# A change to a kernel

A Trainium2 kernel in raw Bass. Each change is traced through the code before it is run; then its result is given, and at the end why.

## The inputs

From the reference program:

~~~python
D_MODEL = 1024
BATCH = 1
SEQ = 256
DEPTH = 2
D_FF = 2816
HEAD_DIM_A = 64
N_HEADS_A = 8
N_KV_HEADS_A = 2
GROUP_A = N_HEADS_A // N_KV_HEADS_A
WINDOW = 128
BLOCK = 128
N_HEADS_B = 8
Q_LORA_RANK = 256
KV_LORA_RANK = 128
QK_NOPE_DIM = 64
QK_ROPE_DIM = 32
QK_DIM_B = QK_NOPE_DIM + QK_ROPE_DIM
V_DIM_B = 64
ROPE_BASE = 10000.0
WIDTH_A = N_HEADS_A * HEAD_DIM_A
WIDTH_B = N_HEADS_B * V_DIM_B
IN_SPLITS = (WIDTH_A, N_KV_HEADS_A * HEAD_DIM_A, N_KV_HEADS_A * HEAD_DIM_A,
             Q_LORA_RANK, KV_LORA_RANK, QK_ROPE_DIM, D_MODEL, D_MODEL)
IN_WIDTH = sum(IN_SPLITS)
IN_OFFSETS = tuple(int(o) for o in np.cumsum(IN_SPLITS)[:-1])
EPS = 1e-6
NEG = -1e30
kernel_name = "hybrid_swa_sink_mla_gated_macaron"
_drawn_inputs = setup_inputs
def setup_inputs(seed: int = 0) -> dict:
    key = jax.random.key(seed)
    ks = iter(jax.random.split(key, 32))
    L = DEPTH
    def w(shape, fan_in):
        return jax.random.normal(next(ks), shape, jnp.float32) * fan_in ** -0.5
    def gain(shape):
        return 1.0 + 0.02 * jax.random.normal(next(ks), shape, jnp.float32)
    x = jax.random.normal(next(ks), (BATCH, SEQ, D_MODEL), jnp.float32)
    start = jax.random.randint(next(ks), (BATCH, 1), 0, 4096, dtype=jnp.int32)
    positions = start + jnp.arange(SEQ, dtype=jnp.int32)[None, :]
    return {
        "x": x,
        "positions": positions,
        "ffn1_norm": gain((L, D_MODEL)),
        "ffn1_w_gate": w((L, D_MODEL, D_FF), D_MODEL),
        "ffn1_w_up": w((L, D_MODEL, D_FF), D_MODEL),
        "ffn1_w_down": w((L, D_FF, D_MODEL), D_FF),
        "mix_norm": gain((L, D_MODEL)),
        "w_in": w((L, D_MODEL, IN_WIDTH), D_MODEL),
        "swa_q_norm": gain((L, HEAD_DIM_A)),
        "swa_k_norm": gain((L, HEAD_DIM_A)),
        "swa_sinks": 0.5 * jax.random.normal(next(ks), (L, N_HEADS_A), jnp.float32),
        "mla_q_lora_norm": gain((L, Q_LORA_RANK)),
        "mla_w_uq": w((L, Q_LORA_RANK, N_HEADS_B * QK_DIM_B), Q_LORA_RANK),
        "mla_kv_lora_norm": gain((L, KV_LORA_RANK)),
        "mla_w_ukv": w((L, KV_LORA_RANK, N_HEADS_B * (QK_NOPE_DIM + V_DIM_B)), KV_LORA_RANK),
        "mla_q_norm": gain((L, QK_DIM_B)),
        "mla_k_norm": gain((L, QK_DIM_B)),
        "w_branch_a": w((L, WIDTH_A, D_MODEL), WIDTH_A),
        "w_branch_b": w((L, WIDTH_B, D_MODEL), WIDTH_B),
        "w_out": w((L, D_MODEL, D_MODEL), D_MODEL),
        "ffn2_norm": gain((L, D_MODEL)),
        "ffn2_w_gate": w((L, D_MODEL, D_FF), D_MODEL),
        "ffn2_w_up": w((L, D_MODEL, D_FF), D_MODEL),
        "ffn2_w_down": w((L, D_FF, D_MODEL), D_FF),
    }
def setup_inputs(seed=0):
    import zlib
    import numpy as np
    out = dict(_drawn_inputs(seed))
    spreads = {}
    factors = {'ffn1_norm': 4.458,
     'mix_norm': 6.258,
     'swa_q_norm': 8.0,
     'swa_k_norm': 8.0,
     'swa_sinks': 22.968,
     'mla_q_lora_norm': 8.0,
     'mla_kv_lora_norm': 8.0,
     'mla_q_norm': 8.0,
     'mla_k_norm': 8.0,
     'ffn2_norm': 5.159}
    for name, (base, spread) in spreads.items():
        noise = np.random.default_rng([zlib.crc32(name.encode()), seed]).standard_normal(out[name].shape)
        drawn = base * np.exp(spread * noise) if base else spread * noise
        out[name] = __import__('jax').numpy.asarray(drawn.astype(out[name].dtype))
    for name, factor in factors.items():
        out[name] = (out[name] * factor).astype(out[name].dtype)
    return out
~~~

## The kernel

This version passes the check below. Parts that the changes do not touch are left out, as marked.

~~~python
from contextlib import ExitStack
import numpy as np
import concourse.bass as bass
from concourse import mybir
F32 = mybir.dt.float32
F32R = mybir.dt.float32r
I32 = mybir.dt.int32
ALU = mybir.AluOpType
ACT = mybir.ActivationFunctionType
AX = mybir.AxisListType.X
P = 128
D_MODEL, SEQ, DEPTH, D_FF = 1024, 256, 2, 2816
TT = SEQ // P
KC = D_MODEL // P
HALF = 512
HA, DA, GA = 8, 64, 4
HB, NOPE, ROPE, VB = 8, 64, 32, 64
QKB = NOPE + ROPE
QRANK, KVRANK = 256, 128
EPS = 1e-6
NEG = -1e30
SCALE_A = DA ** -0.5
SCALE_B = float(np.float32(QKB ** -0.5))
FB = D_FF // P
GU_COLS = 2 * KC * P
DN_COLS = D_MODEL
PROJ_COLS = 512 + 128 + 128 + QRANK + KVRANK + ROPE
Q0, K0, V0, CQ0, CKV0, KR0 = 0, 512, 640, 768, 1024, 1152
UQ_COLS = HB * QKB
UKV_COLS = HB * (NOPE + VB)
MIX = ([("gate", 0)] + [("proj", k) for k in range(KC)] + [("gate", j) for j in range(1, 4)]
# ... lines 32 to 35 left out
MIX_SLOTS = 3
MIX_COLS = {"proj": PROJ_COLS, "gate": GU_COLS, "uq": UQ_COLS, "ukv": UKV_COLS, "branch": GU_COLS, "out": GU_COLS}
MIX0 = FB
FFN2_0 = FB + len(MIX)
BLOCKS = 2 * FB + len(MIX)
def at_block(kind, j):
    return MIX0 + MIX.index((kind, j))
assert FB % 2 == 0 and len(MIX) % MIX_SLOTS == 0
GATE_BANK = (0, 2, 0, 2, 3, 2, 3, 2)
A_ORDER, A_BANK = (0, 4, 1, 5, 2, 6, 3, 7), (4, 5, 6, 7, 4, 5, 6, 7)
Q_BANK, K_BANK, K_ORDER = (4, 5, 6, 7), (0, 1, 3, 7), (3, 0, 1, 2)
X_BANK = (2, 3, 4, 6, 5, 7, 2, 3)
RS_BANK = (5, 2, 5)
PROJ_GROUPS = ((0, 384), (384, 768), (768, PROJ_COLS))
PROJ_BANK = ((4, 5, 1), (6, 7, 3))
RS_STEPS = 2
A_GAIN = [SCALE_A * 2.0 ** (8.0 * (h + 1) / HA) for h in range(HA)]
TWO_PI = 2 * np.pi
TWO_PI_PARTS = (6.28125, float(np.float32(TWO_PI - 6.28125) // 2 ** -20 * 2 ** -20), 0.0)
TWO_PI_PARTS = TWO_PI_PARTS[:2] + (float(np.float32(TWO_PI - TWO_PI_PARTS[0] - TWO_PI_PARTS[1])),)
HALF_PI = float(np.float32(np.pi / 2))
PI_IN = 3.1415925
ROUND = 1.5 * 2.0 ** 23
TAB_STEPS = 7 + 2 * 11
V_STEPS = 18
SEGS = 3
class Signal:
    def __init__(self, sem, per_layer, first=0):
        self.sem, self.per_layer, self.first = sem, per_layer, first
    def at(self, layer, k):
        return layer * self.per_layer + (k + 1 + self.first)
def build(nc, x_in, pos_in, cols_in, rows_in, w_ffn, w_proj, w_gate, w_uq, w_ukv, w_branch, w_out,
          masks_in, freq_in, out):
    with ExitStack() as ctx:
        def sb(name, shape, dt=F32):
            return ctx.enter_context(nc.sbuf_tensor(name, shape, dt))
        def signal(name, per_layer, first=0):
            return Signal(ctx.enter_context(nc.semaphore(name)), per_layer, first)
# ... lines 74 to 76 left out
        raw_gu, wh_gu, wl_gu = ([w[:, i * GU_COLS:(i + 1) * GU_COLS] for i in range(2)] for w in (w_raw, w_hi, w_lo))
# ... lines 78 to 94 left out
        kTA = sb("kTA", [P, SEQ])
        qkB_PT = sb("qkB_PT", [P, 2 * TT * HB * QKB])
        qB = qkB_PT[:, 0:TT * HB * QKB].rearrange("p (t n) -> p t n", t=TT)
        kB = qkB_PT[:, TT * HB * QKB:].rearrange("p (t n) -> p t n", t=TT)
        PT = qkB_PT[:, :].rearrange("p (h n) -> p h n", h=HB)
        qTB = sb("qTB", [QKB, HB, SEQ])
        kTB = sb("kTB", [QKB, HB, SEQ])
        S = sb("S", [P, HB, SEGS * P])
        folded = S[:, :, :].rearrange("p h n -> p (h n)")[:, 4 * HALF:6 * HALF].rearrange("p (b s n) -> p b s n", b=2, s=2)
        oTh = sb("oTh", [P, 8, SEQ], F32R)
        oTl = sb("oTl", [P, 8, SEQ], F32R)
        SG = sb("SG", [P, KC, 2 * SEQ])
        ident = sb("ident", [P, P])
        maskA = sb("maskA", [P, SEGS * P])
        maskB = sb("maskB", [P, SEGS * P])
        negdist = maskA
        posk_i = sb("posk_i", [P, SEQ], I32)
        posk = S[:, 0, 0:SEQ]
        posq_i = sb("posq_i", [P, TT], I32)
        posq = sb("posq", [P, TT])
        turn = sb("turn", [P, 2, TT * 16])
        trig = sb("trig", [P, 2, TT, 16])
        cols = sb("cols", [P, 7 + 3 * KC])
        rows = sb("rows", [P, 2 * ROPE + HA])
        cg = sb("cg", [P, 2, TT, ROPE])
# ... lines 120 to 141 left out
        ps = ctx.enter_context(nc.psum_tensor("ps", [P, 8, HALF], F32))
        raw_gu_in = [signal(f"raw_gu_in{i}", 16 * FB) for i in range(2)]
# ... lines 144 to 148 left out
        lo_gu = signal("lo_gu", BLOCKS, 2)
# ... lines 150 to 165 left out
        g_low = signal("g_low", 2 * FB)
        u_low = signal("u_low", 2 * FB)
        gate_sum = signal("gate_sum", 2 * FB)
        up_sum = signal("up_sum", 2 * FB)
        silu_done = signal("silu_done", 2 * FB)
        prod_done = signal("prod_done", 2 * FB)
        a_hi = signal("a_hi", 2 * FB)
        a_lo = signal("a_lo", 2 * FB)
        acc_done = signal("acc_done", 3 * 3)
        small_in = signal("small_in", 16)
        rows_in_done = signal("rows_in_done", 16)
        x_in_done = [signal(f"x_in_done{h}", 0) for h in range(2)]
        start_in = [signal(f"start_in{i}", 0) for i in range(4)]
        start_hi = signal("start_hi", 0)
        start_lo = signal("start_lo", 0)
        third_hi = signal("third_hi", 0)
        ident_in = signal("ident_in", 0)
        table_in = signal("table_in", 0)
        tab = signal("tab", 0)
        trig_done = signal("trig_done", 1)
        half_set = signal("half_set", 0)
        silu_ready = signal("silu_ready", 0)
        out_done = signal("out_done", 0)
        proj_act = signal("proj_act", 6)
        tanh_done = signal("tanh_done", KC)
# ... lines 191 to 227 left out
        def pt_copied(l, br, h):
            sig = (pt_act, pt_dve)[(br + h // 4) % 2]
            return sig.sem, sig.at(l, br * 4 + h % 4)
# ... lines 231 to 239 left out
        def start_cols(i):
            c = (i % 2) * KC * P + (i // 2) * HALF
            return slice(c, c + HALF)
        block = ctx.enter_context(nc.Block())
        @block.sync
        def _(sp):
            sp.dma_start(ident[:, :], masks_in[0, :, 0:P]).then_inc(ident_in.sem, 16)
            x_tokens = x_in.rearrange("b (t p) d -> p (b t) d", p=P)
            def load_x(h):
                part = slice(h * HALF, (h + 1) * HALF)
                sp.dma_start(x[:, :, part], x_tokens[:, :, part]).then_inc(x_in_done[h].sem, 16)
            def load_piece(i):
                sem = start_in[i].sem if i < 3 else raw_gu_in[0].sem
                sp.dma_start(raw_gu[0][:, start_cols(i)], w_ffn[0, :, start_cols(i)]).then_inc(sem, 16)
            load_x(0)
            load_piece(0)
            load_x(1)
            load_piece(1)
            load_piece(2)
            load_piece(3)
            for s, sem in enumerate((start_in[3].sem, raw_gu_in[1].sem)):
                part = slice(s * KC * P, (s + 1) * KC * P)
                sp.dma_start(raw_gu[1][:, part], w_ffn[1, :, part]).then_inc(sem, 16)
            def load_mix(l, k):
                kind, j = MIX[k]
# ... lines 265 to 267 left out
                if k < 2:
                    sp.wait_ge(lo_gu.sem, lo_gu.at(l, FB - 2 + k))
                elif k == 2:
                    sp.wait_ge(lo_d.sem, lo_d.at(l, FB - 1))
                else:
                    sp.wait_ge(lo_gu.sem, lo_gu.at(l, MIX0 + k - MIX_SLOTS))
                sp.dma_start(mix_raw[k % MIX_SLOTS][:, 0:MIX_COLS[kind]], src[l * count + j])\
                  .then_inc(mix_in[k % MIX_SLOTS].sem, 16)
            def load_small(l):
                sp.dma_start(cols[:, :], cols_in[l]).then_inc(small_in.sem, 16)
                sp.dma_start(rows[:, :], rows_in[l:l + 1, :].to_broadcast([P, 2 * ROPE + HA])).then_inc(rows_in_done.sem, 16)
            def load_gu(row, b):
                sp.dma_start(raw_gu[b], w_ffn[row, :, 0:GU_COLS]).then_inc(raw_gu_in[b].sem, 16)
            def load_d(row, b):
                sp.dma_start(raw_d[b], w_ffn[row, :, GU_COLS:]).then_inc(raw_d_in[b].sem, 16)
            def load_ffn_first(l, w):
                for b in range(2):
                    if w == 1:
                        sp.wait_ge(lo_gu.sem, lo_gu.at(l, MIX0 + OUT + 1 + b))
                    elif l > 0:
                        sp.wait_ge(lo_gu.sem, lo_gu.at(l - 1, FFN2_0 + FB - 2 + b))
                    if l + w > 0:
                        load_gu((2 * l + w) * FB + b, b)
                if l == 0 and w == 0:
                    load_d(0, 0)
                    sp.wait_ge(lo_gu.sem, lo_gu.at(0, 0))
                    load_gu(2, 0)
                    load_d(1, 1)
                    return
                for b in range(2):
                    if w == 1:
                        sp.wait_ge(lo_gu.sem, lo_gu.at(l, MIX0 + OUT + 3))
                    else:
                        sp.wait_ge(lo_d.sem, lo_d.at(l - 1, 2 * FB - 2 + b))
                    load_d((2 * l + w) * FB + b, b)
            def load_ffn_rest(l, w):
                o0 = (0, FFN2_0)[w]
                first = 0
                if l == 0 and w == 0:
                    first = 1
                    sp.wait_ge(lo_gu.sem, lo_gu.at(0, 1))
                    load_gu(3, 1)
                    sp.wait_ge(lo_d.sem, lo_d.at(0, 0))
# ... lines 311 to 313 left out
                with sp.Fori(first, FB // 2 - 1) as i:
                    for b in range(2):
                        row = sp.snap(i * 2 + ((2 * l + w) * FB + b + 2))
                        sp.wait_ge(lo_gu.sem, i * 2 + lo_gu.at(l, o0 + b))
                        load_gu(row, b)
                        sp.wait_ge(lo_d.sem, i * 2 + lo_d.at(l, w * FB + b))
# ... lines 320 to 329 left out
                    load_small(l + 1)
            for i in range(2 * TT):
                t, half = i % 2, slice(i // 2 * HALF, (i // 2 + 1) * HALF)
                sp.wait_ge(x_done.sem, x_done.at(DEPTH - 1, 4 * TT + i))
                sp.dma_start(out[0, t * P:(t + 1) * P, half], x[:, t, half]).then_inc(out_done.sem, 16)
            sp.wait_ge(out_done.sem, 16 * 2 * TT)
            sp.wait_ge(small_in.sem, small_in.per_layer * DEPTH)
            sp.wait_ge(rows_in_done.sem, rows_in_done.per_layer * DEPTH)
        @block.gpsimd
        def _(pool):
            for s in (gu_used, d_used, lo_gu, lo_d):
                pool.sem_inc(s.sem, s.first)
            pool.memset(minus_half[:, :], -0.5).then_inc(half_set.sem, 1)
            pool.wait_ge(half_set.sem, 1)
            for h in range(2):
                pool.wait_ge(x_in_done[h].sem, 16)
                pool.sem_inc(x_done.sem, TT)
            step = [0]
            def then(ins):
                step[0] += 1
                ins.then_inc(tab.sem, 1)
                pool.wait_ge(tab.sem, step[0])
            def inverse_rms(l, n):
                done = [0]
                def then_rs(ins):
                    ins.then_inc(rs_done.sem, 1)
                    pool.wait_ge(rs_done.sem, rs_done.at(l, n * RS_STEPS + done[0]))
                    done[0] += 1
                pool.wait_ge(ms_var.sem, ms_var.at(l, n))
                then_rs(pool.tensor_tensor(rs[:, :], rs_step[:, 1, :], minus_half[:, 0:TT], ALU.pow))
                then_rs(pool.tensor_scalar(half_rs[:, :], rs[:, :], 0.5, None, ALU.mult))
# ... lines 361 to 407 left out
        def _(act):
# ... lines 409 to 413 left out
            for l in range(DEPTH):
                def split_mix(k):
                    m, ncols = k % MIX_SLOTS, MIX_COLS[MIX[k][0]]
                    act.wait_ge(mix_in[m].sem, l * mix_in[m].per_layer + 16 * (k // MIX_SLOTS + 1))
                    if k < 2:
                        act.wait_ge(gu_used.sem, gu_used.at(l, MIX0 + k - 2))
                    elif k == 2:
                        act.wait_ge(d_used.sem, d_used.at(l, FB - 1))
                    else:
                        act.wait_ge(gu_used.sem, gu_used.at(l, MIX0 + k - MIX_SLOTS))
                    act.activation(mix_hi[m][:, 0:ncols], mix_raw[m][:, 0:ncols], ACT.Copy).then_inc(hi_gu.sem, 1)
                def split_gu(n, i2, e):
                    b = e % 2
                    act.wait_ge(raw_gu_in[b].sem, i2 * 8 + n * (8 * FB) + 16 * (e // 2 + 1))
                    if e >= 2:
                        act.wait_ge(gu_used.sem, i2 + gu_used.at(n // 2, (0, FFN2_0)[n % 2] + e - 2))
                    elif n % 2:
                        act.wait_ge(gu_used.sem, gu_used.at(n // 2, MIX0 + OUT + 1 + e))
                    elif n > 0:
                        act.wait_ge(gu_used.sem, gu_used.at(n // 2 - 1, FFN2_0 + FB - 2 + e))
                    act.activation(wh_gu[b], raw_gu[b], ACT.Copy).then_inc(hi_gu.sem, 1)
                def start_high(i):
                    act.wait_ge(start_in[i].sem if i < 3 else raw_gu_in[0].sem, 16)
                    act.activation(wh_gu[0][:, start_cols(i)], raw_gu[0][:, start_cols(i)], ACT.Copy)\
                       .then_inc(start_hi.sem if i < 3 else hi_gu.sem, 1)
                def third_high(half):
                    part = slice(half * KC * P, (half + 1) * KC * P)
                    act.wait_ge(raw_gu_in[0].sem, 16 * 2)
                    act.wait_ge(gu_used.sem, gu_used.at(0, 0))
                    act.activation(wh_gu[0][:, part], raw_gu[0][:, part], ACT.Copy)\
                       .then_inc((third_hi, hi_gu)[half].sem, 1)
                def split_d(n, i2, e):
                    b = e % 2
                    act.wait_ge(raw_d_in[b].sem, i2 * 8 + n * (8 * FB) + 16 * (e // 2 + 1))
                    if e == 0 and n % 2:
                        act.wait_ge(gu_used.sem, gu_used.at(n // 2, MIX0 + OUT + 3))
                    else:
                        act.wait_ge(d_used.sem, i2 + (n * FB + e + 1))
                    act.activation(wh_d[b], raw_d[b], ACT.Copy).then_inc(hi_d.sem, 1)
                def gate_low(n, i2, e):
                    b = e % 2
                    act.wait_ge(gate_ps.sem, i2 + (n * FB + e + 1))
                    act.activation(folded[:, b, 0, :], ps[:, 2 * b, SEQ:2 * SEQ], ACT.Copy).then_inc(g_low.sem, 1)
                def gate_silu(n, i2, e):
                    b = e % 2
                    act.wait_ge(z_done.sem, i2 + (n * FB + e + 1))
                    act.activation(silu[:, b, :], silu[:, b, :], ACT.Silu).then_inc(silu_done.sem, 1)
                def up_low(n, i2, e):
                    b = e % 2
                    act.wait_ge(gu_used.sem, i2 + gu_used.at(n // 2, (0, FFN2_0)[n % 2] + e))
                    act.activation(folded[:, b, 1, :], ps[:, 2 * b + 1, SEQ:2 * SEQ], ACT.Copy).then_inc(u_low.sem, 1)
                def prod_high(n, i2, e):
                    b = e % 2
                    act.wait_ge(prod_done.sem, i2 + (n * FB + e + 1))
                    act.activation(aTh[:, b, :], prod[:, b, :], ACT.Copy).then_inc(a_hi.sem, 1)
                def squares(n, h, tokens=range(TT)):
                    for t in tokens:
                        act.wait_ge(x_done.sem, x_done.at(l, 4 * n + h * TT + t - 2 * TT))
                        act.activation(SG[:, 2 * t + h, :], x[:, t, h * HALF:(h + 1) * HALF], ACT.Square,
                                       accum_out=ss[:, 2 * t + h:2 * t + h + 1]).then_inc(ss_done.sem, 1)
                def columns_high(n, part=range(KC)):
                    act.wait_ge(small_in.sem, small_in.per_layer * (l + 1))
                    for c in part:
                        act.wait_ge(ht_ps.sem, ht_ps.at(l, KC * n + c))
                        act.activation(hTh[:, c, :], ps[:, X_BANK[c], c // 6 * SEQ:(c // 6 + 1) * SEQ], ACT.Copy,
                                       scale=cols[:, 7 + n * KC + c:8 + n * KC + c]).then_inc(ht_hi.sem, 1)
                def norm(n):
                    squares(n, 0)
                    columns_high(n)
                    squares(n, 1, (0,))
                def load_table(func):
                    act.activation(scrap[:, 0:1], scrap[:, 1:2], func)
                def spread_rs(n):
                    act.wait_ge(rsb_ps.sem, rsb_ps.at(l, n))
                    act.activation(rsB[:, :], ps[:, RS_BANK[n], 0:SEQ], ACT.Copy).then_inc(rsb_done.sem, 1)
                def ffn(w, split_following):
                    n = 2 * l + w
                    split_d(n, 0, 0)
                    load_table(ACT.Silu)
                    spread_rs(2 * w)
                    gate_low(n, 0, 0)
                    up_low(n, 0, 0)
                    gate_silu(n, 0, 0)
                    if n == 0:
                        third_high(0)
                    prod_high(n, 0, 0)
                    if n == 0:
                        third_high(1)
                    gate_low(n, 0, 1)
                    if n > 0:
                        split_gu(n, 0, 2)
                    gate_silu(n, 0, 1)
                    split_d(n, 0, 1)
                    with act.Fori(0, FB // 2 - 2) as i:
                        for e in (2, 3):
                            up_low(n, i * 2, e - 1)
                            split_gu(n, i * 2, e + 1)
                            prod_high(n, i * 2, e - 1)
                            split_d(n, i * 2, e)
                            gate_low(n, i * 2, e)
# ... lines 514 to 528 left out
                if l == 0:
# ... lines 530 to 539 left out
                    for s, (landed, sig) in enumerate(((start_in[3], start_hi), (raw_gu_in[1], hi_gu))):
                        part = slice(s * KC * P, (s + 1) * KC * P)
                        act.wait_ge(landed.sem, 16)
                        act.activation(wh_gu[1][:, part], raw_gu[1][:, part], ACT.Copy).then_inc(sig.sem, 1)
                ffn(0, lambda: split_mix(0))
                split_mix(1)
# ... lines 546 to 561 left out
                def gate_tanh(j):
                    act.wait_ge(gz_done.sem, gz_done.at(l, j))
                    act.activation(SG[:, j, :], SG[:, j, :], ACT.Tanh, scale=0.5).then_inc(tanh_done.sem, 1)
                gate_tanh(0)
                split_mix(GATE1 + 2)
# ... lines 567 to 584 left out
                for c in range(GA):
                    act.activation(qTA[:, c, :], ps[:, 4 + c // 2, c % 2 * SEQ:(c % 2 + 1) * SEQ], ACT.Copy,
                                   scale=q_scale[:, c:c + 1]).then_inc(a_T.sem, 1)
                act.activation(kTA[:, :], ps[:, 6, 0:SEQ], ACT.Copy, scale=cols[:, 4:5]).then_inc(a_T.sem, 1)
                split_mix(UQ + 1)
                gate_tanh(3)
                split_mix(GATE4)
                act.wait_ge(gu_used.sem, gu_used.at(l, at_block("ukv", 0)))
                act.activation(vB[:, 0, :], ps[:, 3, :], ACT.Copy).then_inc(v_copied.sem, 1)
                act.activation(vB[:, 1, :], ps[:, 2, :], ACT.Copy).then_inc(v_copied.sem, 1)
                act.activation(sq[:, 0:2 * HALF].rearrange("p (b n) -> p b n", b=2), ps[:, 0:2, :], ACT.Square)\
                   .then_inc(k_sq.sem, 1)
                load_table(ACT.Exp)
                split_mix(GATE4 + 1)
                def exps(br, heads):
                    for h in heads:
                        act.wait_ge(top_done.sem, top_done.at(l, 2 * br + h // 4))
                        for t, (a, b) in enumerate(((0, P), (P, SEGS * P))):
                            ins = act.activation(S[:, h, a:b], S[:, h, a:b], ACT.Exp, bias=ntop[:, 2 * h + t:2 * h + t + 1],
                                                 scale=(SCALE_A, SCALE_B)[br], accum_out=den[:, 2 * h + t:2 * h + t + 1])
                        ins.then_inc(p_done.sem, 1)
# ... lines 606 to 611 left out
                def copy_pt(br):
                    for h in range(4 * br, 4 * br + 4):
                        act.wait_ge(pt_ps.sem, pt_ps.at(l, br * HB + h))
                        act.activation(PT[:, h, :], ps[:, 4 + h % 4, 0:SEGS * P], ACT.Copy).then_inc(pt_act.sem, 1)
                def o_high(br):
                    for c in range(2):
                        act.wait_ge(ot_ps.sem, ot_ps.at(l, 2 * br + c))
                        act.activation(oTh[:, 4 * br + 2 * c:4 * br + 2 * c + 2, :].rearrange("p c n -> p (c n)"),
                                       ps[:, c, :], ACT.Copy).then_inc(ot_hi.sem, 1)
                def exp_sinks(half):
                    cells = slice(half * HB, (half + 1) * HB)
                    act.activation(esink[:, cells], sinkx[:, cells], ACT.Exp).then_inc(sink_out.sem, 1)
# ... lines 624 to 630 left out
                for f in range(4):
                    act.wait_ge(b_ps.sem, b_ps.at(l, f))
                    act.activation(qTB[:, 2 * f:2 * f + 2, :].rearrange("p h n -> p (h n)"), ps[0:QKB, Q_BANK[f], :],
                                   ACT.Copy, scale=cols[0:QKB, 5:6]).then_inc(bq_T.sem, 1)
                gate_tanh(6)
                for i, f in enumerate(K_ORDER):
                    act.wait_ge(b_ps.sem, b_ps.at(l, 4 + i))
                    act.activation(kTB[:, 2 * f:2 * f + 2, :].rearrange("p h n -> p (h n)"), ps[0:QKB, K_BANK[f], :],
                                   ACT.Copy, scale=cols[0:QKB, 6:7]).then_inc(bk_T.sem, 1)
                copy_pt(0)
                split_mix(BRANCH + 1)
# ... lines 642 to 664 left out
        def _(dve):
            dve.wait_ge(ident_in.sem, 16)
            for l in range(DEPTH):
                def split_mix(k):
                    m, ncols = k % MIX_SLOTS, MIX_COLS[MIX[k][0]]
                    dve.wait_ge(hi_gu.sem, hi_gu.at(l, MIX0 + k))
                    dve.tensor_tensor(mix_lo[m][:, 0:ncols], mix_raw[m][:, 0:ncols], mix_hi[m][:, 0:ncols].bitcast(F32),
                                      ALU.subtract).then_inc(lo_gu.sem, 1)
                def split_gu(n, i2, e):
                    b = e % 2
                    dve.wait_ge(hi_gu.sem, i2 + hi_gu.at(n // 2, (0, FFN2_0)[n % 2] + e))
                    dve.tensor_tensor(wl_gu[b], raw_gu[b], wh_gu[b].bitcast(F32), ALU.subtract).then_inc(lo_gu.sem, 1)
                def split_second(n):
                    for half, sig in enumerate((lo_first, lo_gu)):
                        if n == 0 and half == 0:
                            dve.wait_ge(start_hi.sem, 4)
                        else:
                            dve.wait_ge(hi_gu.sem, hi_gu.at(n // 2, (0, FFN2_0)[n % 2] + 1))
                        part = slice(half * KC * P, (half + 1) * KC * P)
                        dve.tensor_tensor(wl_gu[1][:, part], raw_gu[1][:, part], wh_gu[1][:, part].bitcast(F32), ALU.subtract)\
                           .then_inc(sig.sem, 1)
                def third_low(half):
                    if half == 0:
                        dve.wait_ge(third_hi.sem, 1)
                    else:
                        dve.wait_ge(hi_gu.sem, hi_gu.at(0, 2))
                    part = slice(half * KC * P, (half + 1) * KC * P)
                    ins = dve.tensor_tensor(wl_gu[0][:, part], raw_gu[0][:, part], wh_gu[0][:, part].bitcast(F32), ALU.subtract)
                    if half == 1:
                        ins.then_inc(lo_gu.sem, 1)
                def start_low(i):
                    if i < 3:
                        dve.wait_ge(start_hi.sem, i + 1)
                    else:
                        dve.wait_ge(hi_gu.sem, hi_gu.at(0, 0))
                    dve.tensor_tensor(wl_gu[0][:, start_cols(i)], raw_gu[0][:, start_cols(i)],
                                      wh_gu[0][:, start_cols(i)].bitcast(F32), ALU.subtract)\
                       .then_inc(start_lo.sem if i < 3 else lo_gu.sem, 1)
                def last_square(n, h=1):
                    part = x[:, 1, h * HALF:(h + 1) * HALF]
                    dve.wait_ge(x_done.sem, x_done.at(l, 4 * n + h * TT + 1 - 2 * TT))
                    dve.scalar_tensor_tensor(out=sq[:, h * HALF:(h + 1) * HALF], in0=part, scalar=1.0, in1=part, op0=ALU.mult,
                                             op1=ALU.mult, accum_out=ss[:, 2 + h:3 + h]).then_inc(ss_done.sem, 1)
                def mean_square(n):
                    dve.wait_ge(ss_done.sem, ss_done.at(l, 4 * n + 2 * TT - 1))
                    halves = ss[:, :].rearrange("p (t h) -> p t h", h=2)
                    dve.tensor_tensor(rs_step[:, 0, :], halves[:, :, 0], halves[:, :, 1], ALU.add).then_inc(ms_sum.sem, 1)
                    dve.wait_ge(ms_sum.sem, ms_sum.at(l, n))
                    dve.tensor_scalar(rs_step[:, 1, :], rs_step[:, 0, :], 1.0 / D_MODEL, EPS, ALU.mult, ALU.add)\
                       .then_inc(ms_var.sem, 1)
                def split_d(n, i2, e):
                    b = e % 2
                    dve.wait_ge(hi_d.sem, i2 + (n * FB + e + 1))
                    dve.tensor_tensor(wl_d[b], raw_d[b], wh_d[b].bitcast(F32), ALU.subtract).then_inc(lo_d.sem, 1)
                def gate_z(n, i2, e):
                    b = e % 2
                    dve.wait_ge(g_low.sem, i2 + (n * FB + e + 1))
                    dve.tensor_tensor(folded[:, b, 0, :], ps[:, 2 * b, 0:SEQ], folded[:, b, 0, :], ALU.add)\
                       .then_inc(gate_sum.sem, 1)
                    dve.wait_ge(gate_sum.sem, i2 + (n * FB + e + 1))
                    dve.tensor_tensor(silu[:, b, :], folded[:, b, 0, :], rsB[:, :], ALU.mult).then_inc(z_done.sem, 1)
                def up_prod(n, i2, e):
                    b = e % 2
                    dve.wait_ge(u_low.sem, i2 + (n * FB + e + 1))
                    dve.tensor_tensor(folded[:, b, 1, :], ps[:, 2 * b + 1, 0:SEQ], folded[:, b, 1, :], ALU.add)\
                       .then_inc(up_sum.sem, 1)
                    dve.wait_ge(silu_done.sem, i2 + (n * FB + e + 1))
                    dve.wait_ge(up_sum.sem, i2 + (n * FB + e + 1))
                    dve.tensor_tensor(prod[:, b, :], silu[:, b, :], folded[:, b, 1, :], ALU.mult)\
                       .then_inc(prod_done.sem, 1)
                def prod_low(n, i2, e):
                    b = e % 2
                    dve.wait_ge(a_hi.sem, i2 + (n * FB + e + 1))
                    dve.tensor_tensor(aTl[:, b, :], prod[:, b, :], aTh[:, b, :].bitcast(F32), ALU.subtract)\
                       .then_inc(a_lo.sem, 1)
                def residual(n):
                    for h in range(2):
                        for t in range(TT):
# ... lines 743 to 751 left out
                            dve.scalar_tensor_tensor(out=part, in0=ps[:, 4 + 2 * t + h, :], scalar=factor, in1=part,
                                                     op0=ALU.mult, op1=ALU.add).then_inc(x_done.sem, 1)
                def columns_low(n, part=range(KC)):
                    dve.wait_ge(small_in.sem, small_in.per_layer * (l + 1))
                    for c in part:
                        dve.wait_ge(ht_hi.sem, ht_hi.at(l, KC * n + c))
                        dve.scalar_tensor_tensor(out=hTl[:, c, :], in0=ps[:, X_BANK[c], c // 6 * SEQ:(c // 6 + 1) * SEQ],
                                                 scalar=cols[:, 7 + n * KC + c:8 + n * KC + c],
                                                 in1=hTh[:, c, :].bitcast(F32), op0=ALU.mult, op1=ALU.subtract)\
                           .then_inc(ht_lo.sem, 1)
                def ffn(w, split_following):
                    n = 2 * l + w
                    split_second(n)
                    split_d(n, 0, 0)
                    dve.wait_ge(rsb_done.sem, rsb_done.at(l, 2 * w))
                    gate_z(n, 0, 0)
                    up_prod(n, 0, 0)
                    prod_low(n, 0, 0)
                    if n == 0:
                        third_low(0)
                        third_low(1)
                        gate_z(n, 0, 1)
                    else:
                        gate_z(n, 0, 1)
                        split_gu(n, 0, 2)
                    split_d(n, 0, 1)
                    with dve.Fori(0, FB // 2 - 2) as i:
                        for e in (2, 3):
                            up_prod(n, i * 2, e - 1)
                            split_gu(n, i * 2, e + 1)
                            prod_low(n, i * 2, e - 1)
                            split_d(n, i * 2, e)
                            gate_z(n, i * 2, e)
                    up_prod(n, 0, FB - 3)
                    split_gu(n, 0, FB - 1)
                    prod_low(n, 0, FB - 3)
# ... lines 788 to 812 left out
                def then(ins):
                    ins.then_inc(v.sem, 1)
                    dve.wait_ge(v.sem, v.at(l, chain[0]))
                    chain[0] += 1
                def gate_scale(j):
                    dve.wait_ge(gu_used.sem, gu_used.at(l, at_block("gate", j)))
                    dve.tensor_tensor(SG[:, j, :].rearrange("p (g n) -> p g n", g=2),
                                      ps[:, GATE_BANK[j], :].rearrange("p (g n) -> p g n", g=2),
                                      rsB[:, :].unsqueeze(1).to_broadcast([P, 2, SEQ]), ALU.mult).then_inc(gz_done.sem, 1)
# ... lines 822 to 871 left out
                def scores(br, heads):
                    for i in heads:
                        dve.wait_ge(s_ps.sem, s_ps.at(l, br * HB + i))
                        h, bank = (A_ORDER[i], A_BANK[i]) if br == 0 else (i, 4 + i % 4)
                        added, slope, floor = ((negdist, 1.0 / A_GAIN[h], sink8[:, h:h + 1]), (maskB, 1.0, NEG))[br]
                        for t, (a, b) in enumerate(((0, P), (P, SEGS * P))):
                            cell = 2 * h + t
                            ins = dve.tensor_tensor_reduce(S[:, h, a:b], ps[:, bank, a:b], added[:, a:b], slope, floor, ALU.add,
                                                           ALU.max, top[:, cell:cell + 1])
                        ins.then_inc(s_sb.sem, 1)
# ... lines 882 to 905 left out
                def tops(br, half):
                    g = HB // 2
                    heads, cells = slice(half * g, (half + 1) * g), slice(half * g * TT, (half + 1) * g * TT)
                    dve.wait_ge(s_sb.sem, s_sb.at(l, br * HB + (HB if br == 0 else heads.stop) - 1))
                    ins = dve.tensor_scalar(ntop[:, cells], top[:, cells], -(SCALE_A, SCALE_B)[br], None, ALU.mult)
                    if br == 0:
                        then(ins)
                        ins = dve.tensor_tensor(sinkx[:, cells].rearrange("p (h t) -> p h t", t=TT),
                                                ntop[:, cells].rearrange("p (h t) -> p h t", t=TT),
                                                rows[:, 2 * ROPE + heads.start:2 * ROPE + heads.stop].unsqueeze(2)
                                                .to_broadcast([P, g, TT]), ALU.add)
                    ins.then_inc(top_done.sem, 1)
# ... lines 918 to 959 left out
                def copy_pt(br):
                    for h in range(4 - 4 * br, HB - 4 * br):
                        dve.wait_ge(pt_ps.sem, pt_ps.at(l, br * HB + h))
                        dve.tensor_copy(PT[:, h, :], ps[:, 4 + h % 4, 0:SEGS * P]).then_inc(pt_dve.sem, 1)
                def o_low(br):
                    for c in range(2):
                        dve.wait_ge(ot_hi.sem, ot_hi.at(l, 2 * br + c))
                        part = slice(4 * br + 2 * c, 4 * br + 2 * c + 2)
                        dve.tensor_tensor(oTl[:, part, :].rearrange("p c n -> p (c n)"), ps[:, c, :],
                                          oTh[:, part, :].rearrange("p c n -> p (c n)").bitcast(F32),
                                          ALU.subtract).then_inc(ot_lo.sem, 1)
                def branch_ready(br, p):
                    if p % 2 == 0:
                        dve.wait_ge(br_ps.sem, br_ps.at(l, br * 2 + p // 2))
                    else:
                        dve.wait_ge(gu_used.sem, gu_used.at(l, MIX0 + BRANCH + br * 2 + p // 2))
                def gate_a(p):
                    branch_ready(0, p)
                    dve.wait_ge(tanh_done.sem, tanh_done.at(l, 2 * p + 1))
                    part = SG[:, 2 * p:2 * p + 2, 0:SEQ]
                    dve.scalar_tensor_tensor(out=part, in0=part, scalar=1.0, in1=ps[:, p, :].rearrange("p (c n) -> p c n", c=2),
                                             op0=ALU.add, op1=ALU.mult).then_inc(gated_a.sem, 1)
                def merge_b(p):
                    branch_ready(1, p)
                    m2 = merge[:, p % 2, :, :]
                    dve.scalar_tensor_tensor(out=m2, in0=SG[:, 2 * p:2 * p + 2, SEQ:], scalar=1.0,
                                             in1=ps[:, p, :].rearrange("p (c n) -> p c n", c=2),
                                             op0=ALU.add, op1=ALU.mult).then_inc(gated_b.sem, 1)
                    dve.wait_ge(gated_b.sem, gated_b.at(l, p))
                    dve.tensor_tensor(m2, m2, SG[:, 2 * p:2 * p + 2, 0:SEQ], ALU.add).then_inc(merged.sem, 1)
                    dve.wait_ge(m_hi.sem, m_hi.at(l, p))
                    dve.tensor_tensor(hTl[:, 2 * p:2 * p + 2, :], m2, hTh[:, 2 * p:2 * p + 2, :].bitcast(F32), ALU.subtract)\
                       .then_inc(m_lo.sem, 1)
# ... lines 993 to 1035 left out
        def _(pe):
            def mm(dst, w, m, start, stop):
                return pe.matmul(dst, w, m, start=start, stop=stop, skip_group_check=True)
            def weight_by_act(dst, wh, wl, mh, ml, start, stop):
                mm(dst, wh, mh, start, False)
                mm(dst, wh, ml, False, False)
                return mm(dst, wl, mh, False, stop)
            def act_by_weight(dst, ah, al, wh, wl, start, stop):
                mm(dst, ah, wh, start, False)
                mm(dst, ah, wl, False, False)
                return mm(dst, al, wh, False, stop)
            def keep_warm(n):
                for _ in range(n):
                    pe.matmul(ps[:, 1, 0:P], ident[:, :], ident[:, :], start=True, stop=True, skip_group_check=True)
            pe.wait_ge(ident_in.sem, 16)
            keep_warm(7)
            for l in range(DEPTH):
                def columns(n, halves=(0, 1)):
                    for h in halves:
                        pe.wait_ge(x_done.sem, x_done.at(l, 4 * n + (h + 1) * TT - 1 - 2 * TT))
                        for c in range(4 * h, 4 * h + 4):
                            if c >= 6:
                                pe.wait_ge(ht_lo.sem, ht_lo.at(l, KC * n + c - 6))
                            for t in range(TT):
                                ins = pe.transpose(ps[:, X_BANK[c], c // 6 * SEQ + t * P:c // 6 * SEQ + (t + 1) * P],
                                                   x[:, t, c * P:(c + 1) * P], ident[:, :])
                            ins.then_inc(ht_ps.sem, 1)
                def spread_rs(n):
                    pe.wait_ge(rs_done.sem, rs_done.at(l, n * RS_STEPS))
                    for t in range(TT):
                        ins = mm(ps[:, RS_BANK[n], t * P:(t + 1) * P], rs[:, t:t + 1].to_broadcast([P, P]), ident[:, :], True, True)
                    ins.then_inc(rsb_ps.sem, 1)
                def block_ready(o):
                    pe.wait_ge(lo_gu.sem, lo_gu.at(l, o))
                    return mix_hi[(o - MIX0) % MIX_SLOTS], mix_lo[(o - MIX0) % MIX_SLOTS]
                def two_halves(dst, hi, lo, n):
                    for k in range(KC):
                        pe.wait_ge(ht_lo.sem, ht_lo.at(l, KC * n + k))
                        for s in range(2):
                            c = (s * KC + k) * P
                            ins = weight_by_act(dst[:, s * SEQ:(s + 1) * SEQ], hi[:, c:c + P], lo[:, c:c + P],
                                                hTh[:, k, :], hTl[:, k, :], k == 0 and s == 0, k == KC - 1)
                    return ins
                def high(bank, hi, k, first):
                    mm(ps[:, bank, :], hi, hT[:, k, :, :].rearrange("p s n -> p (s n)"), first, False)
                def low(bank, lo, k, last):
                    return mm(ps[:, bank, 0:SEQ], lo, hTh[:, k, :], False, last)
                def gate_up(w, i2, e):
                    b = e % 2
                    pe.wait_ge(lo_gu.sem, i2 + lo_gu.at(l, (0, FFN2_0)[w] + e))
                    for s, sig in enumerate((gate_ps, gu_used)):
                        for k in range(KC):
                            c = (s * KC + k) * P
                            high(2 * b + s, wh_gu[b][:, c:c + P], k, k == 0)
                        for k in range(KC):
                            c = (s * KC + k) * P
                            ins = low(2 * b + s, wl_gu[b][:, c:c + P], k, k == KC - 1)
                        ins.then_inc(sig.sem, 1)
                def gate_up_first(w):
                    if l == 0 and w == 0:
                        return gate_up_start()
                    pe.wait_ge(lo_gu.sem, lo_gu.at(l, (0, FFN2_0)[w]))
                    for k in range(KC):
                        pe.wait_ge(ht_lo.sem, ht_lo.at(l, 2 * w * KC + k))
# ... lines 1100 to 1142 left out
                def down(w, i2, e, start=False, stop=False):
                    b = e % 2
                    pe.wait_ge(lo_d.sem, i2 + lo_d.at(l, w * FB + e))
                    pe.wait_ge(a_lo.sem, i2 + a_lo.at(l, w * FB + e))
                    for h in range(2):
                        for t in range(TT):
                            ins = act_by_weight(ps[:, 4 + 2 * t + h, :], aTh[:, b, t * P:(t + 1) * P],
                                                aTl[:, b, t * P:(t + 1) * P], wh_d[b][:, h * HALF:(h + 1) * HALF],
                                                wl_d[b][:, h * HALF:(h + 1) * HALF], start, stop)
                            if stop and h * TT + t < 3:
                                ins.then_inc(acc_done.sem, 1)
                    ins.then_inc(d_used.sem, 1)
# ... lines 1155 to 1227 left out
                def scores_b(heads):
                    for h in heads:
                        if h >= 4:
                            pe.wait_ge(s_sb.sem, s_sb.at(l, HB + h - 4))
                        else:
                            pe.wait_ge(*pt_copied(l, 0, h + 4))
                            if h == 0:
                                pe.wait_ge(bk_T.sem, bk_T.at(l, 3))
                        q, k = qTB[:, h, :], kTB[:, h, :]
                        mm(ps[:, 4 + h % 4, 0:P], q[:, 0:P], k[:, 0:P], True, True)
                        mm(ps[:, 4 + h % 4, P:SEGS * P], q[:, P:SEQ], k, True, True).then_inc(s_ps.sem, 1)
# ... lines 1239 to 1301 left out
                def transpose_group(src, bank, f):
                    for h in (2 * f, 2 * f + 1):
                        for t in range(TT):
                            ins = pe.transpose(ps[0:QKB, bank, (h % 2) * SEQ + t * P:(h % 2) * SEQ + (t + 1) * P],
                                               src[:, t, h * QKB:(h + 1) * QKB], ident[:, :])
                    ins.then_inc(b_ps.sem, 1)
                def transpose_q():
                    pe.wait_ge(q_rot.sem, q_rot.at(l, 0))
                    for f in range(4):
                        transpose_group(qB, Q_BANK[f], f)
                def transpose_k():
                    pe.wait_ge(k_norm.sem, k_norm.at(l, 0))
                    for f in K_ORDER:
                        if K_BANK[f] == 7:
                            pe.wait_ge(bq_T.sem, bq_T.at(l, 3))
                        elif K_BANK[f] == 3:
                            pe.wait_ge(gz_done.sem, gz_done.at(l, 6))
                        transpose_group(kB, K_BANK[f], f)
                def branches(br, p):
                    hi, lo = block_ready(MIX0 + BRANCH + 2 * br + p // 2)
                    groups = ((0, 1), (2, 3)) if p == 0 else ((0, 1, 2, 3),)
                    for g, chunks in enumerate(groups):
                        if p == 0:
                            pe.wait_ge(ot_lo.sem, ot_lo.at(l, 2 * br + g))
                        for j in range(2):
                            for c in chunks:
                                a = (((p % 2) * 2 + j) * 4 + c) * P
                                ins = weight_by_act(ps[:, p, j * SEQ:(j + 1) * SEQ], hi[:, a:a + P], lo[:, a:a + P],
                                                    oTh[:, 4 * br + c, :], oTl[:, 4 * br + c, :], c == 0 and j == 0, c == 3)
                    ins.then_inc((br_ps, gu_used)[p % 2].sem, 1)
# ... lines 1332 to 1364 left out
def kernel(**inputs):
# ... lines 1366 to 1369 left out
    def tiles(w, cols):
        n = w.shape[2] // cols
        return w.reshape(L, w.shape[1] // P, P, n, cols).transpose(0, 3, 2, 1, 4)
    def ffn_blocks(name):
        gate, up = (tiles(a[f"{name}_w_{part}"], P).reshape(L, FB, P, KC * P) for part in ("gate", "up"))
        down = a[f"{name}_w_down"].reshape(L, FB, P, D_MODEL)
        return np.concatenate([gate, up, down], axis=3)
# ... lines 1377 to 1394 left out
    arrays = {
# ... lines 1396 to 1411 left out
        "inv_freq": np.tile((10000.0 ** (-np.arange(16, dtype=f32) / f32(16))).astype(f32), (P, 1)),
# ... lines 1413 to 1415 left out
    args = [nc.dram_tensor(f"in_{k}", v.shape, mybir.dt.from_np(v.dtype), kind="ExternalInput").ap() for k, v in arrays.items()]
    args.append(nc.dram_tensor("out", (1, SEQ, D_MODEL), F32, kind="ExternalOutput").ap())
# ... lines 1418 to 1420 left out
~~~

## The check

Each version is built for the chip and then run in the instruction-level simulator with its race detector on. The run must end, and the outputs must be finite and agree with the reference within bounds. A version can fail by a data race, a semaphore race, a deadlock, NaN or inf, wrong values, a read of memory that it has not written, or a refusal by the build. The simulator fills memory that was never written with NaN and refuses most reads of bytes that still belong to an earlier tile.

## Change 1, to the kernel above

~~~diff
--- before.py
+++ after.py
@@ -104,6 +104,7 @@
         oTh = sb("oTh", [P, 8, SEQ], F32R)
         oTl = sb("oTl", [P, 8, SEQ], F32R)
         SG = sb("SG", [P, KC, 2 * SEQ])
+        third_raw = SG[:, KC // 2:, :].rearrange("p c n -> p (c n)")
         ident = sb("ident", [P, P])
         maskA = sb("maskA", [P, SEGS * P])
         maskB = sb("maskB", [P, SEGS * P])
@@ -289,9 +290,8 @@
                     if l + w > 0:
                         load_gu((2 * l + w) * FB + b, b)
                 if l == 0 and w == 0:
+                    sp.dma_start(third_raw, w_ffn[2, :, 0:GU_COLS]).then_inc(raw_gu_in[0].sem, 16)
                     load_d(0, 0)
-                    sp.wait_ge(lo_gu.sem, lo_gu.at(0, 0))
-                    load_gu(2, 0)
                     load_d(1, 1)
                     return
                 for b in range(2):
@@ -440,7 +440,7 @@
                     part = slice(half * KC * P, (half + 1) * KC * P)
                     act.wait_ge(raw_gu_in[0].sem, 16 * 2)
                     act.wait_ge(gu_used.sem, gu_used.at(0, 0))
-                    act.activation(wh_gu[0][:, part], raw_gu[0][:, part], ACT.Copy)\
+                    act.activation(wh_gu[0][:, part], third_raw[:, part], ACT.Copy)\
                        .then_inc((third_hi, hi_gu)[half].sem, 1)
                 def split_d(n, i2, e):
                     b = e % 2
@@ -493,12 +493,12 @@
                     spread_rs(2 * w)
                     gate_low(n, 0, 0)
                     up_low(n, 0, 0)
+                    if n == 0:
+                        third_high(0)
                     gate_silu(n, 0, 0)
                     if n == 0:
-                        third_high(0)
+                        third_high(1)
                     prod_high(n, 0, 0)
-                    if n == 0:
-                        third_high(1)
                     gate_low(n, 0, 1)
                     if n > 0:
                         split_gu(n, 0, 2)
@@ -689,7 +689,7 @@
                     else:
                         dve.wait_ge(hi_gu.sem, hi_gu.at(0, 2))
                     part = slice(half * KC * P, (half + 1) * KC * P)
-                    ins = dve.tensor_tensor(wl_gu[0][:, part], raw_gu[0][:, part], wh_gu[0][:, part].bitcast(F32), ALU.subtract)
+                    ins = dve.tensor_tensor(wl_gu[0][:, part], third_raw[:, part], wh_gu[0][:, part].bitcast(F32), ALU.subtract)
                     if half == 1:
                         ins.then_inc(lo_gu.sem, 1)
                 def start_low(i):
@@ -766,13 +766,13 @@
                     dve.wait_ge(rsb_done.sem, rsb_done.at(l, 2 * w))
                     gate_z(n, 0, 0)
                     up_prod(n, 0, 0)
-                    prod_low(n, 0, 0)
                     if n == 0:
                         third_low(0)
+                    prod_low(n, 0, 0)
+                    gate_z(n, 0, 1)
+                    if n == 0:
                         third_low(1)
-                        gate_z(n, 0, 1)
                     else:
-                        gate_z(n, 0, 1)
                         split_gu(n, 0, 2)
                     split_d(n, 0, 1)
                     with dve.Fori(0, FB // 2 - 2) as i:
~~~

### Trace

1. Hunks in order.
- Hunk 1: new name `third_raw`, a view of `SG[:, 4:, :]` flattened, F32.
- Hunk 2: on SP, `load_ffn_first(0, 0)` loses `sp.wait_ge(lo_gu.sem, lo_gu.at(0, 0))` and `load_gu(2, 0)`. A DMA of `w_ffn[2]` into `third_raw` is issued ahead of `load_d(0, 0)`, adding 16 to `raw_gu_in[0]`.
- Hunk 3: `third_high` on ACT reads `third_raw` and still writes `wh_gu[0]`.
- Hunk 4: on ACT, `third_high(0)` moves ahead of `gate_silu(n, 0, 0)`, and `third_high(1)` ahead of `prod_high`.
- Hunk 5: `third_low` on DVE reads `third_raw` and still writes `wl_gu[0]`.
- Hunk 6: on DVE, `third_low(0)` precedes `prod_low`, and `gate_z(n, 0, 1)` precedes `third_low(1)` when n is 0.

2. Hunk 1, size and bytes. `GU_COLS = 2 * 8 * 128 = 2048`; chunks 4 to 7 of `SG` hold 4 * 512 = 2048 F32 values, so the shapes match. It is a view, so no space is added. Does anything else touch chunks 4 to 7 early? `squares` writes `SG[:, 2 * t + h, :]`, whose indices are 0, 1, 2, 3. The first printed writer of chunks 4 and up is `gate_scale(j)`, which waits for `gu_used` of a mix block. That comes after FFN 1, whose third block needs the `lo_gu` increment of `third_low(1)`, itself behind both reads. Disjoint early, ordered late; aliases in lines 120 to 141 are left out.

3. Hunk 2, the removed wait. What did it order besides the reuse of `raw_gu[0]`? The increments of `raw_gu_in[0]` at start-up are:
- `load_piece(3)`: `sem = start_in[i].sem if i < 3 else raw_gu_in[0].sem`, plus 16;
- the third block's load, plus 16.

The waits are `start_high(3)`: `act.wait_ge(start_in[i].sem if i < 3 else raw_gu_in[0].sem, 16)`, and `third_high`: `act.wait_ge(raw_gu_in[0].sem, 16 * 2)`.
Before the change, `lo_gu.at(0, 0)` = 0 + 0 + 1 + 2 = 3. The Pool pre-increment supplies 2, and `start_low(3)` supplies the third. `start_low(3)` waits for `hi_gu.at(0, 0)`, which `start_high(3)` increments after its own wait for 16. Thus the second load was issued only after the first wait had passed.

4. After the change, does another line restore that order? On SP, the printed sequence from `load_piece(3)` is the two DMAs into `raw_gu[1]`, then the calls reaching `load_ffn_first(0, 0)`. Inside it, for l = 0 and w = 0, neither wait branch of the `b` loop is taken, and `l + w > 0` is false. The next statement is the new DMA. Part of the calling sequence lies in lines 320 to 329; no printed line waits there for piece 3.

5. Does issue order on SP protect the threshold? The Trainium skill's page "DMA: Bandwidth & Descriptors" states that completion is not FIFO per issuing engine and that an intermediate value does not say which bytes landed. It warns that two DMAs in flight sharing one semaphore can meet a wait from a mixture of their engine completions. Here both transfers span 128 partitions, so each contributes sixteen separate +1 writes. Piece 3 might stand at 12 while the third block stands at 4: the sum is 16 and `start_high(3)` proceeds with part of `raw_gu[0][:, start_cols(3)]` not landed. The finding is a wait for 16 that either DMA's increments can meet.

6. The wait for 32 in `third_high`. It needs both full transfers, 16 + 16. The next load into `raw_gu[0]` is in the Fori at i = 1, b = 0, behind `lo_gu.at(0, 2)`, which needs `third_low(1)`. That count holds: row 4 brings 48, matching `split_gu` for block 4, 16 * (4 // 2 + 1).

7. Hunks 3 and 5, operands. ACT Copy and DVE subtract over F32 SBUF slices of 1024 are legal. `wh_gu[0]` and `wl_gu[0]` are overwritten behind `gu_used.at(0, 0)`, directly on ACT and through `third_hi` or `hi_gu` on DVE.

8. Hunks 4 and 6, a cycle? ACT: `up_low(0)`, `third_high(0)`, silu, `third_high(1)`, `prod_high(0)`. `third_high` needs only loads and `gu_used`, which `up_low(0)` already awaited. DVE `up_prod(0)` needs the silu, which needs no later DVE step; `third_low(0)` follows its `third_hi`. `gate_z(0, 0, 1)` awaits `gate_low` of block 1, fed by `split_second`, already issued. PE's second block is left out, but block 1's operands need nothing from `third_low(1)`. No cycle is seen.

9. Weighing. Space, shapes, reuse and the reordered chains close. The shared start-up semaphore does not: its 16 threshold has two unordered sources on any schedule, with a stale read of piece 3 as its consequence. The semaphore race is expected to be reported first, with a data race on `raw_gu[0]` next in rank.

Verdict before the run: it fails with a semaphore race (chance of passing: 8 in 100).

### Result

The version failed with a semaphore race.

~~~text
SemaphoreRace: Activation (I-566) waits for semaphore $100 raw_gu_in0 >= 16, which can be met by SP (I-58) (incremented it to 16) and also by SP (I-61) (incremented it to 32): on hardware the wait may pass after either.
~~~

## Why change 1 failed

Another version passed the same check. Against the failing version:

~~~diff
--- before.py
+++ after.py
@@ -176,7 +176,8 @@
         small_in = signal("small_in", 16)
         rows_in_done = signal("rows_in_done", 16)
         x_in_done = [signal(f"x_in_done{h}", 0) for h in range(2)]
-        start_in = [signal(f"start_in{i}", 0) for i in range(4)]
+        start_in = [signal(f"start_in{i}", 0) for i in range(5)]
+        third_in = signal("third_in", 0)
         start_hi = signal("start_hi", 0)
         start_lo = signal("start_lo", 0)
         third_hi = signal("third_hi", 0)
@@ -250,7 +251,7 @@
                 part = slice(h * HALF, (h + 1) * HALF)
                 sp.dma_start(x[:, :, part], x_tokens[:, :, part]).then_inc(x_in_done[h].sem, 16)
             def load_piece(i):
-                sem = start_in[i].sem if i < 3 else raw_gu_in[0].sem
+                sem = start_in[i if i < 3 else 4].sem
                 sp.dma_start(raw_gu[0][:, start_cols(i)], w_ffn[0, :, start_cols(i)]).then_inc(sem, 16)
             load_x(0)
             load_piece(0)
@@ -290,7 +291,7 @@
                     if l + w > 0:
                         load_gu((2 * l + w) * FB + b, b)
                 if l == 0 and w == 0:
-                    sp.dma_start(third_raw, w_ffn[2, :, 0:GU_COLS]).then_inc(raw_gu_in[0].sem, 16)
+                    sp.dma_start(third_raw, w_ffn[2, :, 0:GU_COLS]).then_inc(third_in.sem, 16)
                     load_d(0, 0)
                     load_d(1, 1)
                     return
@@ -339,6 +340,7 @@
         def _(pool):
             for s in (gu_used, d_used, lo_gu, lo_d):
                 pool.sem_inc(s.sem, s.first)
+            pool.sem_inc(raw_gu_in[0].sem, 16 * 2)
             pool.memset(minus_half[:, :], -0.5).then_inc(half_set.sem, 1)
             pool.wait_ge(half_set.sem, 1)
             for h in range(2):
@@ -433,12 +435,12 @@
                         act.wait_ge(gu_used.sem, gu_used.at(n // 2 - 1, FFN2_0 + FB - 2 + e))
                     act.activation(wh_gu[b], raw_gu[b], ACT.Copy).then_inc(hi_gu.sem, 1)
                 def start_high(i):
-                    act.wait_ge(start_in[i].sem if i < 3 else raw_gu_in[0].sem, 16)
+                    act.wait_ge(start_in[i if i < 3 else 4].sem, 16)
                     act.activation(wh_gu[0][:, start_cols(i)], raw_gu[0][:, start_cols(i)], ACT.Copy)\
                        .then_inc(start_hi.sem if i < 3 else hi_gu.sem, 1)
                 def third_high(half):
                     part = slice(half * KC * P, (half + 1) * KC * P)
-                    act.wait_ge(raw_gu_in[0].sem, 16 * 2)
+                    act.wait_ge(third_in.sem, 16)
                     act.wait_ge(gu_used.sem, gu_used.at(0, 0))
                     act.activation(wh_gu[0][:, part], third_raw[:, part], ACT.Copy)\
                        .then_inc((third_hi, hi_gu)[half].sem, 1)
~~~

The change drops `sp.wait_ge(lo_gu.sem, lo_gu.at(0, 0))` and issues the `third_raw` DMA at once, while it still adds 16 to `raw_gu_in[0]`. `load_piece(3)` also adds 16 there, and `start_high(3)` waits for only 16.

In the passing kernel the removed wait was for 3: Pool supplies 2 and `start_low(3)` the third. `start_low(3)` follows `start_high(3)` through `hi_gu`, so the second load began only after the wait for 16 had passed.

The message names I-566, I-58 and I-61. These are likely `start_high(3)`, `load_piece(3)` and the `third_raw` load, since exactly two DMAs, the `w_ffn[1]` halves, are issued between the two loads. The message gives the rule: a wait that either of two increments can meet, with neither increment ordered after the other, is a race.

The repair gives piece 3 `start_in[4]` and the third block `third_in`, each with its own wait for 16. `pool.sem_inc(raw_gu_in[0].sem, 16 * 2)` restores the 32 that later waits assume, so row 4 still reaches 48. This cures the fault, because each start-up threshold now has one source.

A chip could be harmed too (not run): the Trainium skill's DMA page says that early engine completions of one DMA can fill another's count. ACT could then copy part of `raw_gu[0]` that had not landed.

The trace in hindsight. The forecast was right. Step 3 decided it by recounting the removed wait as 3 and showing that it held the second load behind the wait for 16; step 5 supplied the completion rule.

The message settles step 4's doubt: no wait between I-58 and I-61 orders the second load behind I-566. Step 4 rested partly on left-out lines 320 to 329, step 2 on left-out lines 120 to 141 for aliases, and step 8 on the left-out PE second block. The passing version keeps `third_raw` in `SG`, and its pass turned up no fault there in the simulator.

Step 9's second fault, a data race on `raw_gu[0]`, follows from the same early wait; the passing version lacks it, since `start_in[4]` counts piece 3 alone.

To carry over. When a change issues a DMA earlier by removing a wait, check whether that wait also kept the DMA's increment apart from an earlier DMA's on the same semaphore, and recount every lower threshold waited for there.
